# A change to a kernel

A Trainium2 kernel in raw Bass. Each change is traced through the code before it is run; then its result is given, and at the end why.

## The inputs

From the reference program:

~~~python
D_MODEL = 1024
BATCH = 1
SEQ = 256
DEPTH = 2
GRID_W = 64
CTX_LEN = 256
N_EVEN = (DEPTH + 1) // 2
N_ODD = DEPTH // 2
N_MOD = 6
A_HEAD_DIM = 64
A_WIDTH = D_MODEL // 2
A_HEADS = A_WIDTH // A_HEAD_DIM
DECAY_RANK = 64
ICLR_RANK = 64
GATE_RANK = 128
DECAY_SCALE = math.exp(-0.5)
GN_EPS = 64e-5
A_PROJ = 3 * A_WIDTH + 2 * DECAY_RANK + 2 * ICLR_RANK + GATE_RANK
A_SPLITS = (A_WIDTH, 2 * A_WIDTH, 3 * A_WIDTH,
            3 * A_WIDTH + DECAY_RANK, 3 * A_WIDTH + 2 * DECAY_RANK,
            3 * A_WIDTH + 2 * DECAY_RANK + ICLR_RANK, 3 * A_WIDTH + 2 * DECAY_RANK + 2 * ICLR_RANK)
B_WIDTH = D_MODEL // 2
B_BLOCK_DIM = 64
B_BLOCKS = B_WIDTH // B_BLOCK_DIM
CONV_W = 4
LRU_C = 8.0
EVEN_PROJ = A_PROJ + 2 * B_WIDTH
EVEN_MIX = A_WIDTH + B_WIDTH
C_QK_DIM = 64
C_V_DIM = 2 * C_QK_DIM
C_HEADS = D_MODEL // C_V_DIM
C_WIDTH = C_HEADS * C_V_DIM
Q_BLOCK = 128
ROPE_BASE = 10000.0
N_KEYS = 128
N_EXPERTS = N_KEYS * N_KEYS
PEER_HEADS = 8
PEER_QDIM = 256
~~~

The reference program's inputs, by name, type and shape:

~~~text
x: float32 [1, 256, 1024]
c: float32 [1, 1024]
ctx: float32 [1, 256, 1024]
c_ctx: float32 [1024]
w_mod: float32 [2, 1024, 6144]
b_mod: float32 [2, 6144]
even_w_in: float32 [1, 1024, 2944]
even_mu: float32 [1, 1920]
even_w_out: float32 [1, 1024, 1024]
rwkv_w0: float32 [1, 2, 512]
rwkv_w_up: float32 [1, 2, 64, 512]
rwkv_a0: float32 [1, 2, 512]
rwkv_a_up: float32 [1, 2, 64, 512]
rwkv_g_up: float32 [1, 128, 512]
rwkv_k_k: float32 [1, 512]
rwkv_k_a: float32 [1, 512]
rwkv_r_k: float32 [1, 8, 64]
rwkv_ln_w: float32 [1, 512]
rwkv_ln_b: float32 [1, 512]
lru_conv_w: float32 [1, 4, 512]
lru_conv_b: float32 [1, 512]
lru_wa: float32 [1, 2, 8, 64, 64]
lru_ba: float32 [1, 2, 512]
lru_wx: float32 [1, 2, 8, 64, 64]
lru_bx: float32 [1, 2, 512]
lru_lam: float32 [1, 2, 512]
attn_w_qkv: float32 [1, 1024, 3072]
attn_q_g: float32 [1, 64]
attn_k_g: float32 [1, 64]
attn_lam_q1: float32 [1, 64]
attn_lam_k1: float32 [1, 64]
attn_lam_q2: float32 [1, 64]
attn_lam_k2: float32 [1, 64]
attn_sub_g: float32 [1, 128]
attn_w_o: float32 [1, 1024, 1024]
peer_w_q: float32 [2, 1024, 2048]
peer_keys: float32 [2, 2, 128, 128]
peer_u: float32 [2, 16384, 1024]
peer_v: float32 [2, 16384, 1024]
~~~

## The kernel

This version passes the check below. Parts that the changes do not touch are left out, as marked.

~~~python
import math
from contextlib import ExitStack
import numpy as np
import concourse.bass as bass
from concourse import mybir
F32 = mybir.dt.float32
U32 = mybir.dt.uint32
ALU = mybir.AluOpType
ACT = mybir.ActivationFunctionType
AX = mybir.AxisListType.X
P = 128
D = 1024
KD = D // P
TILES = 4
TOK = TILES * P
SEG = TOK // 2
HEADS = 8
HD = 64
# ... lines 19 to 28 left out
RMS_EPS = 1e-6
# ... lines 30 to 33 left out
TOPK = 16
NKEYS = 128
LAM_INIT = 0.8 - 0.6 * math.exp(-0.3)
SHIFT1, SCALE1, GATE1, SHIFT2, SCALE2, GATE2 = range(6)
ROPE_BASE = 10000.0
class Chain:
    def __init__(self, eng, sem):
        self.eng, self.sem, self.n = eng, sem, 0
    def __call__(self, ins):
        ins.then_inc(self.sem, 1)
        self.n = self.n + 1
        self.eng.wait_ge(self.sem, self.n)
class Phase:
# ... lines 47 to 52 left out
    def sb(self, name, shape, dt=F32):
        return self.stack.enter_context(self.nc.sbuf_tensor(f"{name}_{Phase.made}", shape, dt))
    def sems(self, *names):
        new = [self.nc.alloc_semaphore(f"{n}_{Phase.made}") for n in names]
        self.handles += new
        return new
# ... lines 59 to 65 left out
def constants():
# ... lines 67 to 76 left out
    for n in range(LEVELS):
        b = 1 << n
        low = ((t // (2 * b)) == (j // (2 * b))) & ((t // b) % 2 == 1) & ((j // b) % 2 == 0)
# ... lines 80 to 88 left out
    return {
# ... lines 90 to 96 left out
        "c_iota": np.tile(np.arange(TOPK, dtype=f), (P, 1)),
        "c_rope": np.ascontiguousarray(tab.reshape(2, P, 2, 64).transpose(1, 0, 2, 3)),
    }
def modulation(nc, a, mod, scol, sel):
    RING = 3
    with Phase(nc) as ph:
# ... lines 103 to 109 left out
        ps = ph.ps
        c_in, sel_in, b_in, scol_zero, scol_done, tanh_done, half_done, silu_done, part_mm, acc_done, sums_mm, row_done, rows_out = ph.sems(
            "c_in", "sel_in", "b_in", "scol_zero", "scol_done", "tanh_done", "half_done", "silu_done", "part_mm", "acc_done", "sums_mm", "row_done", "rows_out")
        w_in = ph.sems(*[f"wmod_in{i}" for i in range(RING)])
        with nc.Block() as block:
# ... lines 115 to 129 left out
            def _(act):
                act.wait_ge(c_in, 16)
                nc.scalar.activation(ctanh[:], cin[:], ACT.Tanh, scale=0.5).then_inc(tanh_done, 1)
                for n in range(MOD_CHUNKS):
                    act.wait_ge(part_mm, n + 1)
                    if n >= 2:
                        act.wait_ge(sums_mm, n - 1)
                    nc.scalar.activation(acc[:, n % 2], ps[:, n % 2], ACT.Copy).then_inc(acc_done, 1)
            @block.vector
            def _(dve):
# ... lines 140 to 148 left out
                for n in range(MOD_CHUNKS):
                    dve.wait_ge(sums_mm, n + 1)
                    cols = slice(n * 512, (n + 1) * 512)
# ... lines 152 to 179 left out
def row_of(mod, layer, seg, part):
    return mod[layer, seg, part * D:(part + 1) * D].partition_broadcast(P)
def normalise(nc, ident, X, tiles, mod, layer, shift, scale, hT, h, load_next=None):
    nt = len(tiles)
    with Phase(nc) as ph:
        squares = ph.sb("squares", [P, 2, D])
        bc = ph.sb("bc", [P, 2, 2, D])
        ss = ph.sb("ss", [P, nt])
        ps = ph.ps
        ss_done, mean_done, std_done, h_done, tr_done, ev_done, own, bc_in = ph.sems(
            "ss_done", "mean_done", "std_done", "h_done", "tr_done", "ev_done", "nrm_dve", "bc_in")
        segs = sorted({t // 2 for t in tiles})
        with nc.Block() as block:
            @block.sync
            def _(sp):
                for seg in segs:
                    for i, part in enumerate((shift, scale)):
                        sp.dma_start(bc[:, seg, i], row_of(mod, layer, seg, part)).then_inc(bc_in, 16)
                if load_next:
                    load_next(sp)
            @block.scalar
            def _(act):
                for i, t in enumerate(tiles):
                    if i >= 2:
                        act.wait_ge(ss_done, i - 1)
                    nc.scalar.activation(squares[:, i % 2], X[:, t], ACT.Square, accum_out=ss[:, i:i + 1]).then_inc(ss_done, 1)
                act.wait_ge(mean_done, 1)
                nc.scalar.activation(ss[:], ss[:], ACT.Sqrt).then_inc(std_done, 1)
                for g in range(2 * nt):
                    act.wait_ge(tr_done, g + 1)
                    i, half = g // 2, 4 * (g % 2)
                    nc.scalar.activation(hT[:, half:half + 4, i * P:(i + 1) * P],
                                         ps[:, g % 8].rearrange("p (c t) -> p c t", c=4), ACT.Copy).then_inc(ev_done, 1)
            @block.vector
            def _(dve):
                step = Chain(dve, own)
                dve.wait_ge(ss_done, nt)
                nc.vector.tensor_scalar(ss[:], ss[:], 1.0 / D, RMS_EPS, ALU.mult, ALU.add).then_inc(mean_done, 1)
                dve.wait_ge(std_done, 1)
                step(nc.vector.reciprocal(ss[:], ss[:]))
                dve.wait_ge(bc_in, 32 * len(segs))
                for i, t in enumerate(tiles):
                    seg = t // 2
                    step(nc.vector.scalar_tensor_tensor(h[:, i], X[:, t], ss[:, i:i + 1], bc[:, seg, 1],
                                                        ALU.mult, ALU.mult))
                    nc.vector.tensor_tensor(h[:, i], h[:, i], bc[:, seg, 0], ALU.add).then_inc(h_done, 1)
            @block.tensor
            def _(pe):
                for i in range(nt):
                    pe.wait_ge(h_done, i + 1)
                    for g in (2 * i, 2 * i + 1):
                        for c in range(4):
                            k = 4 * (g % 2) + c
                            m = nc.tensor.transpose(ps[:, g % 8, c * P:(c + 1) * P], h[:, i, k * P:(k + 1) * P], ident[:])
                        m.then_inc(tr_done, 1)
def project_even(nc, a, ident, zT, paR, rkv, kk, low, xb, gateF, wmod, wmod_in):
    RING, PADS, BANKS, SEGW = 5, 3, 4, SEG + 4
# ... lines 237 to 240 left out
    with Phase(nc) as ph:
# ... lines 242 to 245 left out
        tmp = ph.sb("tmp", [P, 2, SEG])
        k_k = ph.sb("k_k", [P, AW])
        ss = ph.sb("ss", [P, TILES, HEADS])
        sq = ph.sb("sq", [P, AW])
        ps = ph.ps
        turn_mm, turned, ss_done, std_done = ph.sems("turn_mm", "turned", "ss_done", "std_done")
        c_in, mm_done, evac_done, pad_used, own, zero_done = ph.sems(
            "c_in", "mm_done", "evac_done", "pad_used", "prj_dve", "zero_done")
        w_in = ph.sems(*[f"win_in{i}" for i in range(RING)])
        with nc.Block() as block:
            @block.sync
            def _(sp):
                sp.dma_start(mu[:, 0], a["mu"]).then_inc(c_in, 16)
                sp.dma_start(cw[:], a["conv"]).then_inc(c_in, 16)
                sp.dma_start(k_k[:], a["rows"][:, 0]).then_inc(c_in, 16)
                for c in range(IN_CHUNKS):
                    if c >= RING:
                        sp.wait_ge(mm_done, c - RING + 1)
                    sp.dma_start(wring[:, c % RING], a["w_in"][c]).then_inc(w_in[c % RING], 16)
                for i in range(MOD_RING):
                    sp.dma_start(wmod[:, i], half_chunk(a, i)).then_inc(wmod_in[i], 16)
# ... lines 267 to 348 left out
def rglru(nc, a, xb, gateF, yT, mod, scol, sel, wmod, wmod_in):
    with Phase(nc) as ph:
# ... lines 351 to 365 left out
        ps = ph.ps
# ... lines 367 to 370 left out
        c_in, g_in, spx, spe, spl, gate_mm, th_done, la_done, a_done, v_done, m_done, ix_done, own = ph.sems(
# ... lines 372 to 375 left out
            def _(sp):
                sp.dma_start(gcol[:], a["gate_c"]).then_inc(c_in, 16)
                sp.dma_start(gw[:], a["gate_w"]).then_inc(g_in, 16)
                for i in range(MOD_RING, 2 * MOD_CHUNKS):
                    sp.wait_ge(part_mm, i - MOD_RING + 1)
                    sp.dma_start(wmod[:, i % MOD_RING], half_chunk(a, i)).then_inc(wmod_in[i % MOD_RING], 16)
# ... lines 382 to 517 left out
def rwkv_scan(nc, a, ident, low, rkv, kk, O, KT):
    UNITS = [(0, 0), (1, 1), (0, 1), (1, 0), (0, 2), (1, 3), (0, 3), (1, 2)]
    NU = len(UNITS)
    seen_tile = {}
    for n, (_, t) in enumerate(UNITS):
        seen_tile.setdefault(t, n)
    with Phase(nc) as ph:
# ... lines 525 to 549 left out
        X = ph.sb("X", [P, HEADS, P])
# ... lines 551 to 557 left out
        ps = ph.ps
# ... lines 559 to 566 left out
        cols = lambda h: slice(HD * h, HD * h + HD)
# ... lines 568 to 575 left out
        with nc.Block() as block:
            @block.sync
            def _(sp):
                sp.dma_start(up[:], a["up"]).then_inc(up_in, 16)
                for dst, src in ((tri[:], a["c_tri"]), (k_a[:], a["rows"][:, 1]), (ends_w[:], a["c_ends"]), (seen[:], a["c_seen"]),
                                 (level[:], a["c_level"]), (blocks[:], a["c_blocks"])):
                    sp.dma_start(dst, src).then_inc(c_in, 16)
            @block.tensor
            def _(pe):
# ... lines 585 to 592 left out
                def sums(n):
# ... lines 594 to 598 left out
                def turn(n, part):
# ... lines 600 to 616 left out
                def scores(n, side, banks, ready, pair):
# ... lines 618 to 727 left out
            def _(act):
# ... lines 729 to 738 left out
                def sums(n):
# ... lines 740 to 746 left out
                def turn(n, part):
                    b = n % 2
                    if 0 in part:
                        act.wait_ge(ends_mm, n + 1)
                        nc.scalar.activation(ends[:, b], ps[:, 7, 0:2 * PAIRS].rearrange("p (a b) -> p a b", b=2), ACT.Exp).then_inc(ends_done, 1)
                    for i in part:
                        act.wait_ge(tr_mm, 4 * n + i + 1)
                        if i < 2:
                            nc.scalar.activation(qrF[:, b, :, i], ps[:, 6 + i].rearrange("p (a t) -> p a t", a=PAIRS), ACT.Copy).then_inc(tr_done, 1)
                            continue
                        nc.scalar.activation((bF, kF)[i - 2][:, b], ps[:, 4 + i].rearrange("p (a t) -> p a t", a=PAIRS),
                                             ACT.Copy).then_inc(tr_done, 1)
# ... lines 759 to 924 left out
def rwkv_finish(nc, a, ident, low, rkv, O, KT, yT):
    with Phase(nc) as ph:
# ... lines 927 to 932 left out
        ps = ph.ps
        c_in, th_done, sg_done, o_mm, g_mm, var_done, std_done, rk_done, bonus_done, y_done, tr_mm, ev_done, own, pool_own = ph.sems(
            "c_in", "th_done", "sg_done", "o_mm", "g_mm", "var_done", "std_done", "rk_done", "bonus_done", "y_done", "tr_mm",
            "ev_done", "fin_dve", "fin_pool")
        heads = lambda x: x.rearrange("p t (h d) -> p (t h) d", h=HEADS)
# ... lines 938 to 940 left out
        with nc.Block() as block:
            @block.sync
            def _(sp):
                sp.dma_start(rows[:], a["rows"][:, 2:5]).then_inc(c_in, 16)
                sp.dma_start(g_up[:], a["g_up"]).then_inc(c_in, 16)
            @block.scalar
            def _(act):
                nc.scalar.activation(sg[:], low[:, GD], ACT.Tanh, scale=0.5).then_inc(th_done, 1)
                act.wait_ge(var_done, 1)
                nc.scalar.activation(st[:], st[:], ACT.Sqrt).then_inc(std_done, 1)
                for t in range(TILES):
                    act.wait_ge(tr_mm, t + 1)
                    nc.scalar.activation(yT[:, 0:4, t * P:(t + 1) * P], ps[:, 4 + t].rearrange("p (c t) -> p c t", c=4),
                                         ACT.Copy).then_inc(ev_done, 1)
            @block.gpsimd
            def _(pool):
                step = Chain(pool, pool_own)
                pool.wait_ge(c_in, 32)
                step(nc.gpsimd.tensor_tensor(KT[:], KT[:], rkv[:, 0], ALU.mult))
                nc.gpsimd.tensor_tensor(KT[:], KT[:], row(0), ALU.mult).then_inc(rk_done, 1)
            @block.vector
            def _(dve):
# ... lines 963 to 966 left out
                dve.wait_ge(o_mm, TILES)
# ... lines 968 to 977 left out
                dve.wait_ge(std_done, 1)
# ... lines 979 to 983 left out
                dve.wait_ge(g_mm, TILES)
# ... lines 985 to 987 left out
            def _(pe):
                for t in range(TILES):
                    for c in range(4):
                        m = nc.tensor.transpose(ps[:, 4 + t, c * P:(c + 1) * P], O[:, t, c * P:(c + 1) * P], ident[:])
                    m.then_inc(o_mm, 1)
                pe.wait_ge(sg_done, 1)
                pe.wait_ge(c_in, 32)
                for t in range(TILES):
                    nc.tensor.matmul(ps[:, t], sg[:, t * P:(t + 1) * P], g_up[:], start=True, stop=True).then_inc(g_mm, 1)
                for t in range(TILES):
                    pe.wait_ge(y_done, t + 1)
# ... lines 999 to 1049 stand in the diff
    QUERY_AT, EXP_AT = {0: (0, 2), 1: (2, 3), 2: (3, 4), 3: (4, 6), 4: (6, 7), 5: (7, 8)}, 8
    PART_OF = lambda j: (j // 7, QUERY_AT.get(j % 7)) if j < 14 else (None, None)
# ... lines 1052 to 1065 stand in the diff
        at = ph.sb("at", [P, 2, TOPK], U32)
        cand = ph.sb("cand", [P, TOPK, TOPK])
        best = ph.sb("best", [P, TOPK])
        pos = ph.sb("pos", [P, TOPK], U32)
        hl = ph.sb("hl", [P, 2, TOPK], U32)
        hot = ph.sb("hot", [P, 2, TOPK, TOPK])
        sel = ph.sb("sel", [P, 2, TOPK])
        nmax = ph.sb("nmax", [P, 1])
        ex = ph.sb("ex", [P, TOPK])
        total = ph.sb("total", [P, 1])
        experts = ph.sb("experts", [P, NU + 1, TOPK], U32)
        weights = ph.sb("weights", [P, NU + 1, TOPK])
        wcur = ph.sb("wcur", [P, TOPK])
        dots = ph.sb("dots", [P, TOPK])
        gel = ph.sb("gel", [P, TOPK])
        qT = ph.sb("qT", [P, 2, N])
# ... lines 1082 to 1088 stand in the diff
            "route_own", "unit_own", "tile_own", "pad_done")
        row_in = ph.sems(*[f"row_in{i}" for i in range(RING)])
# ... lines 1091 to 1099 stand in the diff
            @block.gpsimd
            def _(pool):
                for n in range(NU):
# ... lines 1103 to 1108 stand in the diff
                            ring[:, s % RING], None, uv, bass.IndirectOffsetOnAxis(ap=experts[:, n, j:j + 1], axis=0)
                        ).then_inc(row_in[s % RING], 16)
            @block.scalar
            def _(act):
                by_head = scores[:, 0:HEADS * NT].rearrange("p (t h) s n -> p t h s n", h=HEADS)
                def copy_query(slot, m, t0):
                    c = slot * 2 + m
                    act.wait_ge(q_mm, c + 1)
                    act.wait_ge(s_mm, c - 1)
                    nc.scalar.activation(qT[:, m, t0 * P:N], q_bank(m)[:, t0 * P:N], ACT.Copy).then_inc(q_done, 1)
                def copy_scores(slot, m, t0):
                    act.wait_ge(s_mm, slot * 2 + m + 1)
                    head = slot - HEADS if t0 else slot
                    nc.scalar.activation(by_head[:, t0:NT, bass.ds(head, 1), m],
                                         s_bank(m)[:, t0 * P:N].rearrange("p (t h n) -> p t h n", t=NT - t0, h=1),
                                         ACT.Copy).then_inc(s_done, 1)
                def unit(n, slot, t0=0):
                    for j in range(TOPK):
                        if j == EXP_AT:
                            act.wait_ge(max_done, n + 2)
                            nc.scalar.activation(ex[:], best[:], ACT.Exp, bias=nmax[:], accum_out=total[:]).then_inc(exp_done, 1)
                        if slot is not None and j in Q_COPY_AT:
                            copy_query(slot, Q_COPY_AT.index(j), t0)
                        act.wait_ge(dot_done, n * TOPK + j + 1)
# ... lines 1133 to 1135 left out
                def next_h(i):
                    nc.scalar.activation(hcur[:].unsqueeze(1), h[:, bass.ds(i, 1)], ACT.Copy).then_inc(h_ready, 1)
                def tile_end(i, last=False):
                    if not last:
                        act.wait_ge(dot_done, (i + 1) * (HEADS * TOPK))
                        next_h(i + 1)
                    act.wait_ge(mm_done, (i + 1) * (HEADS * TOPK) + DIAGS)
# ... lines 1143 to 1157 stand in the diff
                    unit(n, n + AHEAD)
                with act.Fori(HEADS - AHEAD, HEADS) as n:
                    unit(n, n + AHEAD, 1)
                tile_end(0)
                if NT > 2:
                    with act.Fori(1, NT - 1) as t:
                        with act.Fori(0, HEADS) as hd:
# ... lines 1165 to 1170 left out
            def _(pe):
                def query(slot, m, t0, lo, hi):
                    if lo == 0:
                        pe.wait_ge(wq_in[m], slot * 16)
                        pe.wait_ge(q_done, slot * 2 + m - 1)
                    cols = slice(t0 * P, N)
                    for k in range(lo, hi):
                        i = nc.tensor.matmul(q_bank(m)[:, cols], w_q[:, m, k], hT[:, k, cols], start=(k == 0), stop=(k == KD - 1))
                    if hi == KD:
                        i.then_inc(q_mm, 1)
                def score(slot, m, t0):
                    pe.wait_ge(q_done, slot * 2 + m + 1)
                    pe.wait_ge(s_done, slot * 2 + m - 1)
# ... lines 1184 to 1187 left out
                def unit(n, first, last, slot=None, t0=0):
                    for j in range(TOPK):
                        m, ks = PART_OF(j)
                        if slot is not None and ks:
                            query(slot, m, t0, *ks)
                        if slot is not None and j in SCORE_AT:
                            score(slot, SCORE_AT.index(j), t0)
                        pe.wait_ge(diag_done, n * TOPK + j + 1)
                        for c in range(2):
# ... lines 1197 to 1219 stand in the diff
                for hd in range(HEADS - AHEAD, HEADS):
                    unit(hd, False, hd == HEADS - 1, hd + AHEAD, 1)
                with pe.Fori(1, NT) as t:
                    pe.wait_ge(out_done, t)
                    unit(t * HEADS, True, False)
                    with pe.Fori(1, HEADS - 1) as hd:
                        unit(t * HEADS + hd, False, False)
                    unit(t * HEADS + HEADS - 1, False, True)
            @block.vector
            def _(dve):
# ... lines 1230 to 1233 left out
                def route_part(step, n, part, scored=None):
                    flat = cand[:].rearrange("p i j -> p (i j)")
                    if part == 0:
                        if scored is not None:
                            dve.wait_ge(s_done, scored)
                        if isinstance(n, int) and n == 0:
                            dve.wait_ge(s_done, 2)
# ... lines 1241 to 1256 left out
                    if part == 5:
                        top8(step, best, pos, flat, 8)
                        nc.vector.tensor_scalar(nmax[:], best[:, 0:1], -1.0, None, ALU.mult).then_inc(max_done, 1)
# ... lines 1260 to 1269 left out
                    if part == 9:
                        dve.wait_ge(exp_done, n + 1)
                        step(nc.vector.reciprocal(total[:], total[:]))
                        step(nc.vector.tensor_scalar(weights[:, bass.ds(n, 1)], ex[:].unsqueeze(1), total[:], None, ALU.mult))
                def make_diag(n, j):
                    dve.wait_ge(gelu_done, n * TOPK + j + 1)
                    dve.wait_ge(mm_done, n * TOPK + j + 1)
                    nc.vector.tensor_scalar(diag[:, j % DIAGS], ident[:], gel[:, j:j + 1], wcur[:, j:j + 1],
# ... lines 1278 to 1288 stand in the diff
                    nc.vector.tensor_copy(wcur[:].unsqueeze(1), weights[:, bass.ds(n, 1)]).then_inc(unit_own, 1)
                    dve.wait_ge(unit_own, n + 1)
                    dve.wait_ge(h_ready, i + 1)
                    for j in range(TOPK):
                        dve.wait_ge(row_in[j % RING], (n * (TOPK // RING) + j // RING + 1) * 16)
                        u = ring[:, j % RING, 0:D]
                        nc.vector.tensor_tensor_reduce(u, u, hcur[:], 1.0, 0.0, ALU.mult, ALU.add,
                                                       dots[:, j:j + 1]).then_inc(dot_done, 1)
                        if j >= 2:
                            make_diag(n, j - 2)
                        route_part(step, n + 1, j, scored)
                    make_diag(n, TOPK - 2)
                    make_diag(n, TOPK - 1)
                    dve.wait_ge(diag_done, n * TOPK + TOPK)
                def add(i):
# ... lines 1304 to 1310 stand in the diff
                        unit(i, i * HEADS + hd, hd * 2 + 4 if i == 0 else 2 * (HEADS + AHEAD))
                    if i >= 1:
                        add(i - 1)
                    unit(i, i * HEADS + HEADS - 1, 2 * HEADS + 2 if i == 0 else None)
                add(NT - 1)
def attention_qkv(nc, a, zT, qk, v):
    RING, G = 3, 2 * HEADS
    GROUPS = (slice(0, 2), slice(2, 6))
    parts = [(c, t) for c in range(6) for t in (range(TILES) if c >= 2 else (2, 3))]
    with Phase(nc) as ph:
# ... lines 1321 to 1325 left out
        ss = ph.sb("ss", [P, 6, G])
        ps = ph.ps
        c_in, mm_done, ev_done, mean_done, std_done, own = ph.sems("c_in", "mm_done", "ev_done", "mean_done", "std_done", "qkv_dve")
        w_in = ph.sems(*[f"wqkv_in{i}" for i in range(RING)])
        last_of = {c: max(i for i, p in enumerate(parts) if p[0] == c) for c in range(6)}
        with nc.Block() as block:
            @block.sync
            def _(sp):
                sp.dma_start(gain[:], a["qk_g"]).then_inc(c_in, 16)
                sp.dma_start(rope[:], a["c_rope"]).then_inc(c_in, 16)
                for c in range(6):
                    if c >= RING:
                        sp.wait_ge(mm_done, last_of[c - RING] + 1)
                    sp.dma_start(wring[:, c % RING], a["w_qkv"][c]).then_inc(w_in[c % RING], 16)
            @block.tensor
            def _(pe):
                for i, (c, t) in enumerate(parts):
                    pe.wait_ge(w_in[c % RING], 16 * (c // RING + 1))
                    if i >= 8:
                        pe.wait_ge(ev_done, i - 7)
                    for k in range(KD):
                        m = nc.tensor.matmul(ps[:, i % 8], zT[:, k, t * P:(t + 1) * P], wring[:, c % RING, k],
                                             start=(k == 0), stop=(k == KD - 1))
                    m.then_inc(mm_done, 1)
            @block.scalar
            def _(act):
                for i, (c, t) in enumerate(parts):
                    half = slice(512 * (c % 2), 512 * (c % 2) + 512)
                    dst = v[:, t, half] if c >= 4 else qk[:, 2 + t, half] if c >= 2 else qk[:, t - 2, half]
                    act.wait_ge(mm_done, i + 1)
                    nc.scalar.activation(dst, ps[:, i % 8], ACT.Copy).then_inc(ev_done, 1)
                    if i in (last_of[2], last_of[3] + 2):
                        g = 0 if i == last_of[2] else 1
                        act.wait_ge(mean_done, g + 1)
                        nc.scalar.activation(ss[:, GROUPS[g]], ss[:, GROUPS[g]], ACT.Sqrt).then_inc(std_done, 1)
            @block.vector
            def _(dve):
# ... lines 1363 to 1365 left out
                dve.wait_ge(c_in, 32)
                for i in range(6):
                    if i in (0, 2):
                        g = i // 2
                        group = GROUPS[g]
                        dve.wait_ge(ev_done, last_of[2 * g + 1] + 1)
# ... lines 1372 to 1374 left out
                        nc.vector.tensor_scalar(ss[:, group], ss[:, group], 1.0 / HD, RMS_EPS, ALU.mult, ALU.add).then_inc(mean_done, 1)
                        dve.wait_ge(std_done, g + 1)
# ... lines 1377 to 1389 left out
def attention(nc, a, ident, qk, v, oT):
    NU = 2 * HEADS
    SCALE = HD ** -0.5
    DEEP, TURN, OUT = 3, 6, 7
    with Phase(nc) as ph:
# ... lines 1395 to 1399 left out
        qT = ph.sb("qT", [P, HEADS, 2 * P])
        kT = ph.sb("kT", [P, HEADS, TOK])
        E = ph.sb("E", [P, 2, 2, TOK])
        nmax = ph.sb("nmax", [P, 2, 2])
# ... lines 1404 to 1408 left out
        ss = ph.sb("ss", [P, 2, HEADS])
        ps = ph.ps
        c_in, ls_done, lam_exp, tr_mm, tr_done, s_mm, max_done, exp_done, a_done, at_mm, at_done, pv_mm, sq_done, o_done, var_done, std_done, on_done, ot_mm, ot_done, own = ph.sems(
# ... lines 1412 to 1415 left out
        with nc.Block() as block:
            @block.sync
            def _(sp):
                sp.dma_start(lams[:], a["lams"]).then_inc(c_in, 16)
                sp.dma_start(sub_g[:], a["sub_g"]).then_inc(c_in, 16)
            @block.tensor
            def _(pe):
                def scores(u):
# ... lines 1424 to 1467 left out
            def _(act):
# ... lines 1469 to 1481 left out
                def squares(u):
# ... lines 1483 to 1485 left out
                    nc.scalar.activation(sq[:, u % 2], ps[:, OUT, 0:P], ACT.Square, accum_out=ss[:, u % 2, u // 2:u // 2 + 1]).then_inc(sq_done, 1)
                softmax(0)
                for u in range(NU):
# ... lines 1489 to 1495 left out
                    nc.scalar.activation(aT[:, u % 2].rearrange("p k t -> p (k t)"), ps[:, TURN], ACT.Copy).then_inc(at_done, 1)
                squares(NU - 1)
                act.wait_ge(var_done, 1)
                nc.scalar.activation(ss[:], ss[:], ACT.Sqrt).then_inc(std_done, 1)
                for g in range(4):
                    act.wait_ge(ot_mm, g + 1)
                    half = 4 * (g % 2)
                    nc.scalar.activation(oT[:, half:half + 4, (g // 2) * P:(g // 2 + 1) * P],
                                         ps[:, g].rearrange("p (c t) -> p c t", c=4), ACT.Copy).then_inc(ot_done, 1)
            @block.vector
            def _(dve):
                step = Chain(dve, own)
                tt = nc.vector.tensor_tensor
                dve.wait_ge(c_in, 32)
# ... lines 1510 to 1538 left out
                nc.vector.tensor_scalar(ss[:], ss[:], 1.0 / P, RMS_EPS, ALU.mult, ALU.add).then_inc(var_done, 1)
                dve.wait_ge(std_done, 1)
                step(nc.vector.reciprocal(ss[:], ss[:]))
                step(nc.vector.tensor_scalar(ss[:], ss[:], 1.0 - LAM_INIT, None, ALU.mult))
                dve.wait_ge(o_done, NU)
                for t in range(2):
                    tt(o[:, t], o[:, t], ss[:, t].unsqueeze(2).broadcast_to([P, HEADS, P]), ALU.mult).then_inc(on_done, 1)
def build(nc, a, out):
    mod = nc.dram_tensor("modulation_rows", [2, 2, 6 * D], F32, kind="Internal").ap()
    with ExitStack() as ctx:
        def sb(stack, name, shape):
            return stack.enter_context(nc.sbuf_tensor(name, shape, F32))
        ident = sb(ctx, "ident", [P, P])
        X = sb(ctx, "X", [P, TILES, D])
        load(nc, a, ident, X)
        scol = sb(ctx, "scol", [P, KD, 2])
        sel = sb(ctx, "sel", [P, 2])
        modulation(nc, a, mod, scol, sel)
        wmod_in = [nc.alloc_semaphore(f"wmod1_in{i}") for i in range(MOD_RING)]
# ... lines 1558 to 1565 stand in the diff
                    xb = sb(part, "xb", [P, 4, TOK])
                    gateF = sb(part, "gateF", [P, 4, TOK])
                    wmod = sb(part, "wmod", [P, MOD_RING, GROUPS, 512])
                    with ExitStack() as inner:
                        paR = sb(inner, "paR", [P, 12, TOK])
                        zT = sb(inner, "zT", [P, KD, TOK])
                        with nc.sbuf_tensor("z", [P, TILES, D], F32) as z:
                            normalise(nc, ident, X, every, mod, 0, SHIFT1, SCALE1, zT, z)
                        project_even(nc, a, ident, zT, paR, rkv, kk, low, xb, gateF, wmod, wmod_in)
                    rglru(nc, a, xb, gateF, yT, mod, scol, sel, wmod, wmod_in)
                O = sb(mixer, "O", [P, TILES, AW])
# ... lines 1577 to 1597 stand in the diff
        x_in, = ph.sems("x_in")
        with nc.Block() as block:
            @block.sync
            def _(sp):
                sp.dma_start(ident[:], a["c_ident"]).then_inc(x_in, 16)
                for t in range(TILES):
                    sp.dma_start(X[:, t], a["x_tok"][t]).then_inc(x_in, 16)
                sp.wait_ge(x_in, 16 * (TILES + 1))
def store(nc, X, out):
    with Phase(nc) as ph:
        stored, = ph.sems("stored")
        with nc.Block() as block:
            @block.sync
            def _(sp):
# ... lines 1612 to 1635 stand in the diff
    rows = lambda w: c(w.reshape(KD, P, D).transpose(1, 0, 2))
    col = lambda x: c(x.reshape(-1, P).T)
    rep = lambda x: c(np.broadcast_to(x, (P, *x.shape)))
    blocks = np.zeros((P, 2, 4, 2, P), np.float32)
    for g, w in enumerate((v["lru_wa"][0], v["lru_wx"][0])):
        for b in range(8):
            at = (b % 2) * HD
# ... lines 1643 to 1684 left out
~~~

## The check

Each version is built for the chip and then run in the instruction-level simulator with its race detector on. The run must end, and the outputs must be finite and agree with the reference within bounds. A version can fail by a data race, a semaphore race, a deadlock, NaN or inf, wrong values, a read of memory that it has not written, or a refusal by the build. The simulator fills memory that was never written with NaN and refuses most reads of bytes that still belong to an earlier tile.

## Change 1, to the kernel above

~~~diff
--- before.py
+++ after.py
@@ -999,51 +999,7 @@
                     for c in range(4):
                         m = nc.tensor.transpose(ps[:, 4 + t, c * P:(c + 1) * P], O[:, t, c * P:(c + 1) * P], ident[:])
                     m.then_inc(tr_mm, 1)
-def project_out(nc, weight, yT, X, tiles, mod, layer):
-    with Phase(nc) as ph:
-        w = ph.sb("w", [P, KD, D])
-        gate = ph.sb("gate", [P, 2, D])
-        tmp = ph.sb("tmp", [P, 2, 512])
-        g_in, mm_done, ps_read, added = ph.sems("g_in", "mm_done", "ps_read", "added")
-        w_in = ph.sems(*[f"wout_in{k}" for k in range(KD)])
-        ps = ph.ps
-        parts = [(i, t, n) for i, t in enumerate(tiles) for n in range(2)]
-        HALF = len(parts) // 2
-        with nc.Block() as block:
-            @block.sync
-            def _(sp):
-                for k in range(KD):
-                    sp.dma_start(w[:, k], weight[:, k]).then_inc(w_in[k], 16)
-                for seg in range(2):
-                    sp.dma_start(gate[:, seg], row_of(mod, layer, seg, GATE1)).then_inc(g_in, 16)
-            @block.tensor
-            def _(pe):
-                def product(g, k):
-                    i, t, n = parts[g]
-                    return nc.tensor.matmul(ps[:, g], yT[:, k, i * P:(i + 1) * P], w[:, k, n * 512:(n + 1) * 512],
-                                            start=(k == 0), stop=(k == KD - 1))
-                for k in range(KD):
-                    pe.wait_ge(w_in[k], 16)
-                    for g in range(HALF):
-                        m = product(g, k)
-                        if k == KD - 1:
-                            m.then_inc(mm_done, 1)
-                for g in range(HALF, len(parts)):
-                    for k in range(KD):
-                        m = product(g, k)
-                    m.then_inc(mm_done, 1)
-            @block.vector
-            def _(dve):
-                dve.wait_ge(g_in, 32)
-                for g, (i, t, n) in enumerate(parts):
-                    cols = slice(n * 512, (n + 1) * 512)
-                    dve.wait_ge(mm_done, g + 1)
-                    if g >= 2:
-                        dve.wait_ge(added, g - 1)
-                    nc.vector.tensor_tensor(tmp[:, g % 2], ps[:, g], gate[:, t // 2, cols], ALU.mult).then_inc(ps_read, 1)
-                    dve.wait_ge(ps_read, g + 1)
-                    nc.vector.tensor_tensor(X[:, t, cols], X[:, t, cols], tmp[:, g % 2], ALU.add).then_inc(added, 1)
-def peer_experts(nc, a, layer, ident, tiles, h, hT, scores, X, mod, w_q, w_f, keys, first_in):
+def out_and_experts(nc, a, layer, ident, tiles, weight, yT, X, mod):
     RING, DIAGS, AHEAD = 8, 4, 2
     NT = len(tiles)
     N = NT * P
@@ -1052,14 +1008,30 @@
     SCORE_AT = (7, 14)
     Q_COPY_AT, S_COPY_AT = (7, 14), (9, 15)
     NU = len(tiles) * HEADS
+    SEGS = sorted({t // 2 for t in tiles})
+    seg_of = lambda i: SEGS.index(tiles[i] // 2)
+    PROJ_BANK = lambda i: 4 + 2 * (i % 2)
     LOW = -3.0e38
     uv = a[f"uv{layer}"]
     with Phase(nc) as ph:
+        h = ph.sb("h", [P, NT, D])
+        scores = ph.sb("scores", [P, NU + 1, 2, NKEYS])
+        hT = yT
         ring = ph.sb("ring", [P, RING, 2 * D])
+        w_q = ph.sb("w_q", [P, 2, KD, P])
+        keys = ph.sb("keys", [P, 2, NKEYS])
+        w_f = ring[:, RING - 1].rearrange("p (m k n) -> p m k n", m=2, k=KD)
+        bc = ph.sb("bc", [P, 2, len(SEGS), D])
+        ss = ph.sb("ss", [P, NT])
         diag = ph.sb("diag", [P, DIAGS, P])
         hcur = ph.sb("hcur", [P, D])
         gate = ph.sb("gate", [P, 2, D])
         sums = ph.sb("sums", [P, D])
+        if NT == TILES:
+            w_out = [scores[:, HEADS + 4 * k:HEADS + 4 * k + 4].rearrange("p u s n -> p (u s n)") for k in range(KD - 2)] + [h[:, NT - 1], sums[:]]
+        else:
+            w_all = ph.sb("w_all", [P, KD, D])
+            w_out = [w_all[:, k] for k in range(KD)]
         iota = ph.sb("iota", [P, TOPK])
         sc = ph.sb("sc", [P, 2, NKEYS])
         val = ph.sb("val", [P, 2, TOPK])
@@ -1082,7 +1054,11 @@
         q_bank, s_bank = lambda m: ph.ps[:, 2 + m, 0:N], lambda m: ph.ps[:, 4 + m, 0:N]
         ps = ph.ps
         q_mm, q_done, s_mm, s_done = ph.sems("q_mm", "q_done", "s_mm", "s_done")
-        k_in, wf_in, *wq_in = first_in
+        k_in, wf_in, wq0_in, wq1_in, g1_in, g2_in, bc_in = ph.sems("k_in", "wf_in", "wq0_in", "wq1_in", "g1_in", "g2_in", "bc_in")
+        wq_in = (wq0_in, wq1_in)
+        w_in = ph.sems(*[f"wout_in{k}" for k in range(KD)])
+        proj_mm, ps_read, x_done, ss_done, mean_done, std_done, h_done, tr_mm, ev_done, table_done, out_own = ph.sems(
+            "proj_mm", "ps_read", "x_done", "ss_done", "mean_done", "std_done", "h_done", "tr_mm", "ev_done", "table_done", "out_own")
         (c_in, routed, max_done, exp_done, dot_done, gelu_done, diag_done, mm_done, out_done, h_ready, added, route_own, unit_own,
          tile_own, pad_done) = ph.sems(
             "c_in", "routed", "max_done", "exp_done", "dot_done", "gelu_done", "diag_done", "mm_done", "out_done", "h_ready", "added",
@@ -1091,9 +1067,22 @@
         with nc.Block() as block:
             @block.sync
             def _(sp):
-                sp.dma_start(iota[:], a["c_iota"]).then_inc(c_in, 16)
-                for seg in range(2):
-                    sp.dma_start(gate[:, seg], row_of(mod, layer, seg, GATE2)).then_inc(c_in, 16)
+                for k in range(KD):
+                    sp.dma_start(w_out[k], weight[:, k]).then_inc(w_in[k], 16)
+                for i, seg in enumerate(SEGS):
+                    sp.dma_start(gate[:, i], row_of(mod, layer, seg, GATE1)).then_inc(g1_in, 16)
+                    for j, part in enumerate((SHIFT2, SCALE2)):
+                        sp.dma_start(bc[:, j, i], row_of(mod, layer, seg, part)).then_inc(bc_in, 16)
+                    if i == 0:
+                        for m in range(2):
+                            sp.dma_start(w_q[:, m], a["w_q"][layer, m]).then_inc(wq_in[m], 16)
+                        sp.dma_start(keys[:], a["keys"][:, layer]).then_inc(k_in, 16)
+                        for m in range(2):
+                            sp.dma_start(w_f[:, m], a["w_q"][layer, 2 + m]).then_inc(wf_in, 16)
+                        sp.dma_start(iota[:], a["c_iota"]).then_inc(c_in, 16)
+                sp.wait_ge(x_done, NT)
+                for i, seg in enumerate(SEGS):
+                    sp.dma_start(gate[:, i], row_of(mod, layer, seg, GATE2)).then_inc(g2_in, 16)
                 for c in range(2 * AHEAD, 2 * (HEADS + AHEAD)):
                     sp.wait_ge(q_mm, 2 if c < 2 * AHEAD + 2 else c - 1)
                     sp.dma_start(w_q[:, c % 2], a["w_q"][layer, c % (2 * HEADS)]).then_inc(wq_in[c % 2], 16)
@@ -1103,6 +1092,8 @@
                     pool.wait_ge(routed, n + 1)
                     for j in range(TOPK):
                         s = n * TOPK + j
+                        if s == RING - 1:
+                            pool.wait_ge(q_mm, 2 * AHEAD)
                         if s >= RING:
                             pool.wait_ge(mm_done, DIAGS + s - RING + 1)
                         nc.gpsimd.indirect_dma_start(
@@ -1143,15 +1134,34 @@
                     if not (isinstance(i, int) and i == 0):
                         act.wait_ge(added, i)
                     nc.scalar.activation(sums[:].rearrange("p (c n) -> p c n", c=2), ps[:, 0:2], ACT.Copy).then_inc(out_done, 1)
-                act.wait_ge(q_mm, 2)
-                nc.scalar.activation(qT[:, :, 0:P], ps[:, 6, 0:2 * P].rearrange("p (m t) -> p m t", m=2), ACT.Copy).then_inc(q_done, 2)
-                act.wait_ge(q_mm, 4)
-                nc.scalar.activation(qT[:, :, P:2 * P], ps[:, 2, 0:2 * P].rearrange("p (m t) -> p m t", m=2), ACT.Copy).then_inc(q_done, 2)
+                def root(i):
+                    act.wait_ge(x_done, i + 1)
+                    nc.scalar.activation(h[:, i], X[:, tiles[i]], ACT.Square, accum_out=ss[:, i:i + 1]).then_inc(ss_done, 1)
+                    act.wait_ge(mean_done, i + 1)
+                    nc.scalar.activation(ss[:, i:i + 1], ss[:, i:i + 1], ACT.Sqrt).then_inc(std_done, 1)
+                def turned(i):
+                    for g in range(2):
+                        act.wait_ge(tr_mm, 2 * i + g + 1)
+                        nc.scalar.activation(hT[:, 4 * g:4 * g + 4, i * P:(i + 1) * P],
+                                             ps[:, 2 + g].rearrange("p (c t) -> p c t", c=4), ACT.Copy).then_inc(ev_done, 1)
+                act.wait_ge(pad_done, 1)
+                nc.scalar.activation(nmax[:], scores[:, NU, 0, 0:1], ACT.Sqrt).then_inc(table_done, 1)
+                root(0)
+                turned(0)
+                root(1)
+                for head in range(AHEAD):
+                    act.wait_ge(q_mm, 2 * head + 2)
+                    nc.scalar.activation(qT[:, :, head * P:(head + 1) * P], ps[:, head, 0:2 * P].rearrange("p (m t) -> p m t", m=2),
+                                         ACT.Copy).then_inc(q_done, 2)
                 act.wait_ge(s_mm, 2)
-                nc.scalar.activation(sc[:], ps[:, 7, 0:2 * P].rearrange("p (m n) -> p m n", m=2), ACT.Copy).then_inc(s_done, 2)
+                nc.scalar.activation(sc[:], ps[:, 2, 0:2 * P].rearrange("p (m n) -> p m n", m=2), ACT.Copy).then_inc(s_done, 2)
                 next_h(0)
                 act.wait_ge(s_mm, 4)
-                nc.scalar.activation(scores[:, 1], ps[:, 4, 0:2 * P].rearrange("p (m n) -> p m n", m=2), ACT.Copy).then_inc(s_done, 2)
+                nc.scalar.activation(scores[:, 1], ps[:, 3, 0:2 * P].rearrange("p (m n) -> p m n", m=2), ACT.Copy).then_inc(s_done, 2)
+                for i in range(2, NT):
+                    turned(i - 1)
+                    root(i)
+                turned(NT - 1)
                 act.wait_ge(max_done, 1)
                 nc.scalar.activation(ex[:], best[:], ACT.Exp, bias=nmax[:], accum_out=total[:]).then_inc(exp_done, 1)
                 with act.Fori(0, HEADS - AHEAD) as n:
@@ -1197,23 +1207,52 @@
                             m = nc.tensor.matmul(ps[:, c], diag[:, j % DIAGS], ring[:, j % RING, D + 512 * c:D + 512 * c + 512],
                                                  start=(first and j == 0), stop=(last and j == TOPK - 1), skip_group_check=True)
                         m.then_inc(mm_done, 1)
+                def project(i):
+                    if i >= 2:
+                        pe.wait_ge(ps_read, 2 * (i - 1))
+                    for k in range(KD):
+                        pe.wait_ge(w_in[k], 16)
+                        for c in range(2):
+                            m = nc.tensor.matmul(ps[:, PROJ_BANK(i) + c], yT[:, k, i * P:(i + 1) * P], w_out[k][:, 512 * c:512 * c + 512],
+                                                 start=(k == 0), stop=(k == KD - 1))
+                    m.then_inc(proj_mm, 1)
+                def turn(i):
+                    pe.wait_ge(h_done, i + 1)
+                    if i == 1:
+                        pe.wait_ge(s_done, 2 * AHEAD)
+                    if i >= 2:
+                        pe.wait_ge(ev_done, 2 * i)
+                    for g in range(2):
+                        for c in range(4):
+                            k = 4 * g + c
+                            m = nc.tensor.transpose(ps[:, 2 + g, c * P:(c + 1) * P], h[:, i, k * P:(k + 1) * P], ident[:])
+                        m.then_inc(tr_mm, 1)
                 pe.wait_ge(pad_done, 1)
-                nc.tensor.matmul(ps[:, 6, 0:P], ident[:], ident[:], start=True, stop=True).then_inc(mm_done, DIAGS)
-                for head, (w, q_at) in enumerate(((w_q, 6), (w_f, 2))):
+                nc.tensor.matmul(ps[:, 0, 0:P], ident[:], ident[:], start=True, stop=True).then_inc(mm_done, DIAGS)
+                project(0)
+                project(1)
+                turn(0)
+                pe.wait_ge(ev_done, 2)
+                for head, w in enumerate((w_q, w_f)):
                     for m in range(2):
                         if head == 0:
                             pe.wait_ge(wq_in[m], 16)
                         else:
                             pe.wait_ge(wf_in, 32)
                         for k in range(KD):
-                            i = nc.tensor.matmul(ps[:, q_at, m * P:(m + 1) * P], w[:, m, k], hT[:, k, 0:P], start=(k == 0), stop=(k == KD - 1))
+                            i = nc.tensor.matmul(ps[:, head, m * P:(m + 1) * P], w[:, m, k], hT[:, k, 0:P], start=(k == 0), stop=(k == KD - 1))
                     i.then_inc(q_mm, 2)
                 pe.wait_ge(k_in, 16)
-                for head, s_at in enumerate((7, 4)):
+                for head in range(AHEAD):
                     pe.wait_ge(q_done, 2 * head + 2)
                     for m in range(2):
-                        i = nc.tensor.matmul(ps[:, s_at, m * P:(m + 1) * P], qT[:, m, head * P:(head + 1) * P], keys[:, m], start=True, stop=True)
+                        i = nc.tensor.matmul(ps[:, 2 + head, m * P:(m + 1) * P], qT[:, m, head * P:(head + 1) * P], keys[:, m], start=True, stop=True)
                     i.then_inc(s_mm, 2)
+                for i in range(2, NT):
+                    project(i)
+                    turn(i - 1)
+                turn(NT - 1)
+                pe.wait_ge(ev_done, 2 * NT)
                 unit(0, True, False, AHEAD)
                 with pe.Fori(1, HEADS - AHEAD) as hd:
                     unit(hd, False, False, hd + AHEAD)
@@ -1278,11 +1317,40 @@
                                             ALU.mult, ALU.mult).then_inc(diag_done, 1)
                 nc.vector.memset(scores[:, NU], 0.0).then_inc(pad_done, 1)
                 dve.wait_ge(pad_done, 1)
-                dve.wait_ge(c_in, 48)
+                dve.sem_clear(out_own)
+                ostep = Chain(dve, out_own)
+                def out(i):
+                    t = tiles[i]
+                    dve.wait_ge(g1_in, 16 * (seg_of(i) + 1))
+                    dve.wait_ge(proj_mm, i + 1)
+                    for c in range(2):
+                        cols = slice(512 * c, 512 * c + 512)
+                        tt(h[:, i, cols], ps[:, PROJ_BANK(i) + c], gate[:, seg_of(i), cols], ALU.mult).then_inc(ps_read, 1)
+                    dve.wait_ge(ps_read, 2 * i + 2)
+                    tt(X[:, t], X[:, t], h[:, i], ALU.add).then_inc(x_done, 1)
+                def norm(i):
+                    t, seg, r = tiles[i], seg_of(i), ss[:, i:i + 1]
+                    dve.wait_ge(ss_done, i + 1)
+                    nc.vector.tensor_scalar(r, r, 1.0 / D, RMS_EPS, ALU.mult, ALU.add).then_inc(mean_done, 1)
+                    dve.wait_ge(std_done, i + 1)
+                    ostep(nc.vector.reciprocal(r, r))
+                    dve.wait_ge(bc_in, 32 * (seg + 1))
+                    ostep(nc.vector.scalar_tensor_tensor(h[:, i], X[:, t], r, bc[:, 1, seg], ALU.mult, ALU.mult))
+                    tt(h[:, i], h[:, i], bc[:, 0, seg], ALU.add).then_inc(h_done, 1)
+                out(0)
+                norm(0)
+                out(1)
+                norm(1)
+                dve.wait_ge(c_in, 16)
+                dve.wait_ge(table_done, 1)
                 dve.sem_clear(route_own)
                 first = Chain(dve, route_own)
-                for part in range(TOPK):
+                for part in range(8):
                     route_part(first, 0, part)
+                for i in range(2, NT):
+                    out(i)
+                    norm(i)
+                route_part(first, 0, 9)
                 def unit(i, n, scored=None):
                     dve.sem_clear(route_own)
                     step = Chain(dve, route_own)
@@ -1304,7 +1372,9 @@
                     dve.sem_clear(tile_own)
                     tstep = Chain(dve, tile_own)
                     dve.wait_ge(out_done, i + 1)
-                    tstep(tt(sums[:], sums[:], gate[:, tiles[i] // 2], ALU.mult))
+                    if i == 0:
+                        dve.wait_ge(g2_in, 16 * len(SEGS))
+                    tstep(tt(sums[:], sums[:], gate[:, seg_of(i)], ALU.mult))
                     tt(X[:, tiles[i]], X[:, tiles[i]], sums[:], ALU.add).then_inc(added, 1)
                 for i in range(NT):
                     with dve.Fori(0, HEADS - 1) as hd:
@@ -1558,8 +1628,8 @@
         every, latents = list(range(TILES)), [2, 3]
         with ExitStack() as layer:
             yT = sb(layer, "yT", [P, KD, TOK])
-            low = sb(layer, "low", [P, 3, TOK])
             with ExitStack() as mixer:
+                low = sb(mixer, "low", [P, 3, TOK])
                 rkv = sb(mixer, "rkv", [P, 3, TILES, AW])
                 kk = sb(mixer, "kk", [P, TILES, AW])
                 with ExitStack() as part:
@@ -1577,21 +1647,20 @@
                 KT = sb(mixer, "KT", [P, TILES, AW])
                 rwkv_scan(nc, a, ident, low, rkv, kk, O, KT)
                 rwkv_finish(nc, a, ident, low, rkv, O, KT, yT)
-            project_out(nc, a["w_out"], yT, X, every, mod, 0)
-        peer(nc, a, 0, ident, every, X, mod)
+            out_and_experts(nc, a, 0, ident, every, a["w_out"], yT, X, mod)
         with ExitStack() as layer:
             oT = sb(layer, "oT", [P, KD, SEG])
-            qk = sb(layer, "qk", [P, 6, D])
-            v = sb(layer, "v", [P, TILES, D])
-            with ExitStack() as part:
-                zT = sb(part, "zT1", [P, KD, TOK])
-                with ExitStack() as inner:
-                    z = sb(inner, "z1", [P, TILES, D])
-                    normalise(nc, ident, X, every, mod, 1, SHIFT1, SCALE1, zT, z)
-                attention_qkv(nc, a, zT, qk, v)
-            attention(nc, a, ident, qk, v, oT)
-            project_out(nc, a["w_o"], oT, X, latents, mod, 1)
-        peer(nc, a, 1, ident, latents, X, mod)
+            with ExitStack() as heads:
+                qk = sb(heads, "qk", [P, 6, D])
+                v = sb(heads, "v", [P, TILES, D])
+                with ExitStack() as part:
+                    zT = sb(part, "zT1", [P, KD, TOK])
+                    with ExitStack() as inner:
+                        z = sb(inner, "z1", [P, TILES, D])
+                        normalise(nc, ident, X, every, mod, 1, SHIFT1, SCALE1, zT, z)
+                    attention_qkv(nc, a, zT, qk, v)
+                attention(nc, a, ident, qk, v, oT)
+            out_and_experts(nc, a, 1, ident, latents, a["w_o"], oT, X, mod)
         store(nc, X, out)
 def load(nc, a, ident, X):
     with Phase(nc) as ph:
@@ -1612,24 +1681,6 @@
                 for t in range(2):
                     sp.dma_start(out[0, t * P:(t + 1) * P], X[:, 2 + t]).then_inc(stored, 16)
                 sp.wait_ge(stored, 32)
-def peer(nc, a, layer, ident, tiles, X, mod):
-    nt = len(tiles)
-    with ExitStack() as ctx:
-        h = ctx.enter_context(nc.sbuf_tensor(f"h{layer}", [P, nt, D], F32))
-        scores = ctx.enter_context(nc.sbuf_tensor(f"scores{layer}", [P, nt * HEADS + 1, 2, NKEYS], F32))
-        hT = ctx.enter_context(nc.sbuf_tensor(f"hT{layer}", [P, KD, nt * P], F32))
-        w_q = ctx.enter_context(nc.sbuf_tensor(f"w_q{layer}", [P, 2, KD, P], F32))
-        w_f = ctx.enter_context(nc.sbuf_tensor(f"w_f{layer}", [P, 2, KD, P], F32))
-        keys = ctx.enter_context(nc.sbuf_tensor(f"keys{layer}", [P, 2, NKEYS], F32))
-        k_in, wf_in, *wq_in = first_in = [nc.alloc_semaphore(f"{n}{layer}") for n in ("k_in", "wf_in", "wq0_in", "wq1_in")]
-        def load_first(sp):
-            for m in range(2):
-                sp.dma_start(w_q[:, m], a["w_q"][layer, m]).then_inc(wq_in[m], 16)
-            sp.dma_start(keys[:], a["keys"][:, layer]).then_inc(k_in, 16)
-            for m in range(2):
-                sp.dma_start(w_f[:, m], a["w_q"][layer, 2 + m]).then_inc(wf_in, 16)
-        normalise(nc, ident, X, tiles, mod, layer, SHIFT2, SCALE2, hT, h, load_first)
-        peer_experts(nc, a, layer, ident, tiles, h, hT, scores, X, mod, w_q, w_f, keys, first_in)
 def arrays(v):
     c = np.ascontiguousarray
     chunks = lambda w, n: c(w.reshape(KD, P, w.shape[-1] // n, n).transpose(2, 1, 0, 3))
~~~

### Trace

1. Inventory, in diff order.
- `project_out` and `peer_experts` become `out_and_experts`.
- Set-up: `h`, `scores`, `w_q`, `keys`, `bc`, `ss` are allocated in the phase. `hT` is `yT`, `w_f` is ring slot 7, and `w_out` for four tiles lies in `scores[:, 8:32]`, `h[:, 3]` and `sums`.
- Semaphores: new `g1_in`, `g2_in`, `bc_in`, `w_in[k]`, `proj_mm`, `ps_read`, `x_done`, `ss_done`, `mean_done`, `std_done`, `h_done`, `tr_mm`, `ev_done`, `table_done`, `out_own`.
- Sync queue: weights, GATE1 and SHIFT2/SCALE2 rows, first queries, iota, then GATE2 after `x_done`.
- Pool: a `q_mm` wait at `s == RING - 1`.
- Scalar: `root`, `turned`, and query copies from banks 0 and 1, score copies from 2 and 3.
- Tensor: `project` in banks 4 to 7, `turn` in 2 and 3.
- Vector: `out`, `norm`, route parts 0 to 7, then 9. `add` indexes `gate` by `seg_of`.
- `build`: `low` moves into `mixer`, `qk` and `v` into `heads`; `peer` goes.

2. Does four-tile set-up fit? In bytes: ident, X, scol, sel 16968; yT 16384; h 16384; scores 33 x 1024 = 33792; ring 65536; w_q 8192; keys 1024; bc 16384; ss 16; diag 2048; hcur 4096; gate 8192; sums 4096; iota and sc 1088; val to total about 3784; experts and weights 4224; wcur, dots, gel 192; qT 4096. The sum is about 206.5 thousand bytes against about 212,800 usable, so it fits. The two-tile layer adds 32 KiB of `w_all` but halves or drops much of the rest.

3. Aliases of `w_out`. For k = 0 the slice is units 8 to 11, for k = 5 units 28 to 31; each is 4 x 256 = 1024 floats. The pad is unit 32, so the memset does not touch a weight. `scores[:, 1]` is below unit 8. Could a score for tile 1 land early? `copy_scores` follows `s_mm` from a query inside `unit`, and the tensor queue issues every `project` before that; matmuls complete in program order per the Trainium skill's page on TensorE. `h[:, 3]` is first overwritten by `out(3)` after `proj_mm` 4. `sums` is next written in `tile_end`. These close.

4. `w_f` in ring slot 7 holds 2 x 8 x 128 = 2048 floats, the full slot. The gather for s = 7 waits `q_mm` 4, which is posted when head 1's product from `w_f` is finished. Closed by `pool.wait_ge(q_mm, 2 * AHEAD)`.

5. `hT = yT`. `turned(i)` overwrites columns of tile i after `tr_mm`, which follows `project(i)` on the tensor queue. For i = 1: `project(1)` precedes `turn(0)`. For i = 3: `project(3)`, `turn(2)`, `turn(3)`. No column is lost early.

6. PSUM. `project(2)` reuses banks 4 and 5 after `ps_read` 2, both reads of `out(0)`; `project(3)` waits 4. Banks 2 and 3 go transposes of tile 0, then `ev_done` 2, scores of heads 0 and 1, then `s_done` 4 before `turn(1)`, then `ev_done` 4 before `turn(2)`. Banks 0 and 1 hold queries until `q_done`, which the score loop waits for, before `unit(0)` starts there. `unit` uses banks 2 to 5 after `ev_done` 2*NT; `h_done` 4 before `turn(3)` puts the last `out` read earlier. No two engines meet in a bank.

7. Deadlock. Vector runs out(0), norm(0), out(1), norm(1), parts 0 to 7, out(2), norm(2), out(3), norm(3), part 9. norm(1) needs `root(1)`, after `turned(0)`, after `turn(0)`, after `h_done` 1. out(2) needs `project(2)`, which precedes `turn(1)`. norm(2) needs `turned(1)`, from `turn(1)`, whose `s_done` 4 comes from scalar copies before it. norm(3) needs `turned(2)`. Part 9 needs `exp_done` 1, after `turned(3)`. SP blocks on `x_done` 4 only after all first loads are queued; `w_q` refills come later and `unit(0)` is later still. No cycle appears. The place of `routed` is in lines left out.

8. Vector hazards. `out` waits `ps_read` 2*i + 2 before reading `h[:, i]`; `norm` gets updated X through `x_done` and `ss_done`; reciprocal and the fused multiply go through `ostep`. `nmax` is written by the table warm-up, and `table_done` stands before the route parts. GATE2 overwrites `gate` after `x_done` NT, when GATE1 has been read; `add` waits `g2_in` 32, the full total. Each `tt` from PSUM has one PSUM input, which is legal.

9. Are the DMA counts sound? `w_in[k]` carries one DMA each; `wf_in` and `g2_in` are awaited at their totals; `wq_in[m]` has one load in flight at a time. Now `g1_in` in layer 0, where `SEGS` is [0, 1]. SP issues `sp.dma_start(gate[:, i], row_of(mod, layer, seg, GATE1)).then_inc(g1_in, 16)` for i = 0, then bc, queries, keys, iota, then the same for i = 1. No SP wait stands between. The vector engine's first wait in `out(0)` is `dve.wait_ge(g1_in, 16 * (seg_of(i) + 1))`, that is 16, while up to 32 can arrive.

10. Does issue order close that? The Trainium skill's DMA page says a DMA's 16 counts come from engines that finish independently, and that two in-flight DMAs sharing a semaphore let the first threshold pass on a mixture of their increments. The same queue does not order completion. So a value of 16 may be, say, 12 from segment 0 and 4 from segment 1, with part of `gate[:, 0]` not landed. No other wait of the vector engine before `out(0)` covers this load: `proj_mm` covers weights only.

11. `bc_in` repeats it. Four DMAs add 64 in total; `norm(0)` waits `32 * (seg + 1)` = 32 with the segment-1 pair possibly in flight. The removed `normalise` call waited `32 * len(segs)`, and `project_out` waited `g_in` 32: both full totals. The change replaced them by partial ones. In layer 1 `SEGS` is [1], so both waits are full there.

12. Weighing. Aliases, banks, slots and the wait cycle hold. The partial wait on `g1_in` is met first, in `out(0)` of layer 0, with the one on `bc_in` after it. The increments that meet it can be from either load, so a detector of semaphore races should report it whatever the timing. The forecast is a semaphore race; a pass would require that the same-queue loads be treated as ordered.

Verdict before the run: it fails with a semaphore race (chance of passing: 17 in 100).

### Result

The version failed with a semaphore race.

~~~text
SemaphoreRace: DVE (I-9287) waits for semaphore $112 g1_in_8 >= 16, which can be met by SP (I-5883) (incremented it to 16) and also by SP (I-5892) (incremented it to 32): on hardware the wait may pass after either.
~~~

## Trying a fix

Steps 9 and 10 found it: I-9287 is the `g1_in` wait for 16 in `out(0)`, I-5883 and I-5892 the two GATE1 loads. Step 11 gives the same slip on `bc_in`. Each segment needs its own count. Full-total waits would also do, but would hold segment 0 for segment 1.

~~~diff
--- before.py
+++ after.py
@@ -1055,5 +1055,7 @@
         ps = ph.ps
         q_mm, q_done, s_mm, s_done = ph.sems("q_mm", "q_done", "s_mm", "s_done")
-        k_in, wf_in, wq0_in, wq1_in, g1_in, g2_in, bc_in = ph.sems("k_in", "wf_in", "wq0_in", "wq1_in", "g1_in", "g2_in", "bc_in")
+        k_in, wf_in, wq0_in, wq1_in, g2_in = ph.sems("k_in", "wf_in", "wq0_in", "wq1_in", "g2_in")
+        g1_in = ph.sems(*[f"g1_in{i}" for i in range(len(SEGS))])
+        bc_in = ph.sems(*[f"bc_in{i}" for i in range(len(SEGS))])
         wq_in = (wq0_in, wq1_in)
         w_in = ph.sems(*[f"wout_in{k}" for k in range(KD)])
@@ -1071,7 +1073,7 @@
                     sp.dma_start(w_out[k], weight[:, k]).then_inc(w_in[k], 16)
                 for i, seg in enumerate(SEGS):
-                    sp.dma_start(gate[:, i], row_of(mod, layer, seg, GATE1)).then_inc(g1_in, 16)
+                    sp.dma_start(gate[:, i], row_of(mod, layer, seg, GATE1)).then_inc(g1_in[i], 16)
                     for j, part in enumerate((SHIFT2, SCALE2)):
-                        sp.dma_start(bc[:, j, i], row_of(mod, layer, seg, part)).then_inc(bc_in, 16)
+                        sp.dma_start(bc[:, j, i], row_of(mod, layer, seg, part)).then_inc(bc_in[i], 16)
                     if i == 0:
                         for m in range(2):
@@ -1322,5 +1324,5 @@
                 def out(i):
                     t = tiles[i]
-                    dve.wait_ge(g1_in, 16 * (seg_of(i) + 1))
+                    dve.wait_ge(g1_in[seg_of(i)], 16)
                     dve.wait_ge(proj_mm, i + 1)
                     for c in range(2):
@@ -1335,5 +1337,5 @@
                     dve.wait_ge(std_done, i + 1)
                     ostep(nc.vector.reciprocal(r, r))
-                    dve.wait_ge(bc_in, 32 * (seg + 1))
+                    dve.wait_ge(bc_in[seg], 32)
                     ostep(nc.vector.scalar_tensor_tensor(h[:, i], X[:, t], r, bc[:, 1, seg], ALU.mult, ALU.mult))
                     tt(h[:, i], h[:, i], bc[:, 0, seg], ALU.add).then_inc(h_done, 1)
~~~

Each `g1_in` semaphore now carries one load and is awaited at 16; each `bc_in` semaphore carries two and is awaited at 32, so no uncounted load can meet either wait. Layer 0 holds two more semaphores and layer 1 none more. Steps 3 to 8 find aliases, banks and wait order sound. The main risk is a second fault behind this one, perhaps around the left-out route parts. Chance of passing: 82 in 100.

The patched version passed the check.

The run confirms that the split of both semaphores passes the check in the simulator; the patched version was not run on a chip. The patch cures the fault: each wait now asks for the full count of its own segment's loads. It keeps segment 0 free of segment 1 and gives up only two more semaphores in layer 0. The `g1_in` and `bc_in` hunks were not tested apart, so the one on `bc_in` is not proven alone.

## Why change 1 failed

The deciding rule is in the Trainium skill's DMA page: a load's counts come from engines that finish independently, so loads in flight together on one semaphore can fill a threshold between them. The code that change 1 replaced waited for full totals, `dve.wait_ge(g_in, 32)` and `32 * len(segs)`. On a chip `gate[:, 0]` could be read before it had landed, since that page reports stale data from such sharing.

The trace in hindsight. The forecast before the run was right, for the right cause. Steps 9 and 10 decided it, and step 11 named the second place, which the patched version mends too. Step 2 added up the printed allocations, and step 7 left the place of `routed` open; the patched version, which keeps that layout and those waits, settles that it fits and, in the simulator, that it ends. The aliases and bank turns of steps 3 to 6 are likewise unchanged in it.

To carry over. When a wait asks for less than all that DMAs may add to a semaphore, check whether each DMA that it does not count is ordered after the wait, or after the completion of the DMAs that it counts. If some DMA is ordered after neither, the wait races, even when one queue issues them all. A semaphore for each part removes the race, and so does a wait for the full total or an issue of the uncounted DMAs that is ordered after the wait or after the completion of the counted ones.
